# Convolution, memory, causal and grouped-query attention blocks with feed-forward layers

A Trainium2 kernel in raw Bass, and a series of changes to it. Each change is traced through the code, then its result is given.

The kernel runs 512 tokens through a gated convolution with memory attention, a causal attention block, two feed-forward layers and two grouped-query layers. SP streams weight units into four `raw` slots; ScalarE and GpSimd split each unit into `w_hi` and `w_lo`, and TensorE accumulates three products per slice into PSUM banks. Activations are split into `xs_hi` by ScalarE and `xs_lo` by VectorE, which also computes the inverse norms, most convolution taps and the softmax bookkeeping. Each engine runs its own program, and counting semaphores such as `unit_used`, `acc_free`, `split_hi` and `split_lo` order every hand-over of a buffer or bank.

## The inputs

The reference program's inputs, by name, type and shape:

~~~text
x: float32 [1, 512, 1024]
mem: float32 [1, 256, 1024]
g_mix: float32 [2, 1024]
w_in_a: float32 [1, 1024, 1792]
b_glu: float32 [1, 1536]
w_dw_a: float32 [1, 31, 768]
b_dw_a: float32 [1, 768]
ln_g: float32 [1, 768]
ln_b: float32 [1, 768]
g_kv: float32 [1024]
w_kvf: float32 [1024, 1548]
b_f: float32 [12]
w_in_b: float32 [1, 1024, 1024]
g_mem: float32 [1024]
w_mem_kv: float32 [2, 1024, 512]
w_out: float32 [2, 1024, 1024]
g_ffn: float32 [2, 1024]
w_up: float32 [2, 1024, 5632]
w_dw_f: float32 [2, 3, 5632]
b_dw_f: float32 [2, 5632]
w_down: float32 [2, 2816, 1024]
g_final: float32 [1024]
w_in_2: float32 [2, 1024, 2816]
w_out_2: float32 [2, 1024, 1024]
pre_g_2: float32 [2, 1024]
post_g_2: float32 [2, 1024]
ln_a_g_2: float32 [2, 512]
ln_a_b_2: float32 [2, 512]
spatial_w_2: float32 [2, 8, 128, 128]
spatial_b_2: float32 [2, 8, 128]
q_norm_g_2: float32 [2, 64]
k_norm_g_2: float32 [2, 64]
~~~

## The kernel

This version passes the check below. Parts that the changes do not touch are left out, as marked.

~~~python
from contextlib import ExitStack
import concourse.bass as bass
from concourse import mybir
P = 128
T = 512
TM = 256
D = 1024
KT = D // P
HD = 64
MIX = 768
MT = MIX // P
CW = 31
PE_TAPS = 8
DVE_TAPS = CW - PE_TAPS
ROOT_BITS = float(0x5F3759DF)
DFF = 2816
FT = DFF // P
QT = T // P
UNIT = KT * P
SLOTS = 4
AHEAD = SLOTS - 1
N_FOX = 12
N_MEM = 4
N_GQA = 8
DA = 512
AT = DA // P
RMS_EPS = 1e-6
LN_EPS = 1e-5
EPS_2 = 1e-6
NEG = -1e30
UP_UNITS = 2 * FT
DOWN_PER_TILE = 3
DOWN_UNITS = DOWN_PER_TILE * KT
U_GLU = 0
U_QM0 = U_GLU + 2 * MT
U_MEM = U_QM0 + 2
# ... lines 37 to 39 left out
U_KVF = U_DN0 + DOWN_UNITS
U_Q = U_KVF + 2 * MT + 1
# ... lines 42 to 47 left out
UNITS = U_IN2 + 2 * L2_UNITS
def accs_before(u):
    n = u
    for first in (U_DN0, U_DN1):
        inside = min(max(u - first, 0), DOWN_UNITS)
        n -= inside - inside // DOWN_PER_TILE
    return n
PARAMS = {}
# ... lines 56 to 66 left out
N_PARAMS = _place_params()
class Tally:
    def __init__(self, sem, engine):
        self.sem, self.engine, self.n, self.at = sem, engine, 0, 0
    def did(self, ins):
        self.n += 1
        ins.then_inc(self.sem, 1)
        return ins
    def wait(self):
        self.engine.wait_ge(self.sem, self.at + self.n)
    def link(self, ins):
        self.did(ins)
        self.wait()
def two_blocks(nc, wstream, xT, memT, params, consts, rope, wsT, sbT, out):
    f32, f32r, bf16 = mybir.dt.float32, mybir.dt.float32r, mybir.dt.bfloat16
    i32 = mybir.dt.int32
    ALU = mybir.AluOpType
    ACT = mybir.ActivationFunctionType
    AX = mybir.AxisListType
    MUL, ADD, SUB = ALU.mult, ALU.add, ALU.subtract
    ctx = ExitStack()
    with ctx:
# ... lines 89 to 113 left out
        chan_sum = put("chan_sum", [P, T], f32, fs_at)
        rstd_ln = put("rstd_ln", [P, T], f32, fs_at + (T + 8) * 4)
        rstd = put("rstd", [P, T], f32)
        sq_sum = put("sq_sum", [P, T], f32)
        mem_kv1 = put("mem_kv1", [P, 4, TM], f32)
# ... lines 119 to 144 left out
        def col(name, k=0):
            return par[:, PARAMS[name] + k:PARAMS[name] + k + 1]
# ... lines 147 to 149 left out
        take = region()
        memx = take("memx", [P, KT, TM])
        mem_hi = take("mem_hi", [P, KT, TM], f32r)
        mem_lo = take("mem_lo", [P, KT, TM], f32r)
        glu = take("glu", [P, MT, T + CW - 1])
        conv = take("conv", [P, MT, T])
        qm0 = take("qm0", [P, 2, T])
        mem_kv0 = take("mem_kv0", [P, 4, TM])
        vm0 = take("vm0", [P, 2, TM])
        pt0 = [take(f"pt0_{i}", [P, 2, T]) for i in range(2)]
        sqm = [take(f"sqm{i}", [P, TM]) for i in range(2)]
        sqm_sum = take("sqm_sum", [P, TM])
# ... lines 162 to 190 left out
        def o_sb(m):
            return pt2[m // QT][:, m % QT, :]
        bank = [ctx.enter_context(nc.psum_tensor(f"bank{i}", [P, T], f32)) for i in range(8)]
# ... lines 194 to 199 left out
        def sem(name):
            return ctx.enter_context(nc.semaphore(name))
# ... lines 202 to 212 left out
        split_hi = sem("split_hi")
        split_lo = sem("split_lo")
        squared = sem("squared")
        sq_added = sem("sq_added")
# ... lines 217 to 223 left out
        act_did = sem("act_did")
        memsplit_hi = sem("memsplit_hi")
        memsplit_lo = sem("memsplit_lo")
        x_normed = sem("x_normed")
        mem_normed = sem("mem_normed")
        glu_ok = sem("glu_ok")
        diag_ok = sem("diag_ok")
        conv_up = sem("conv_up")
        conv_down = sem("conv_down")
        s_sum = sem("s_sum")
        s_norm = sem("s_norm")
        s_act = sem("s_act")
        s_cent = sem("s_cent")
        vt_up = sem("vt_up")
        vt_down = sem("vt_down")
        at_s = sem("at_s")
        at_max = sem("at_max")
        at_exp = sem("at_exp")
        at_inv = sem("at_inv")
        at_p = sem("at_p")
        at_t = sem("at_t")
        at_pt = sem("at_pt")
        at_o = sem("at_o")
        f_act = sem("f_act")
        f_done = sem("f_done")
        tap_mid = sem("tap_mid")
        tap0 = sem("tap0")
        taps = sem("taps")
        silu_g = sem("silu_g")
        h_mul = sem("h_mul")
        h_hi = sem("h_hi")
        h_lo = sem("h_lo")
        q_sq = sem("q_sq")
        q_gain = sem("q_gain")
        rot_up = sem("rot_up")
        rope_ok = sem("rope_ok")
        ga_silu = sem("ga_silu")
        gb_silu = sem("gb_silu")
        tok_up = sem("tok_up")
        tok_down = sem("tok_down")
        z_up = sem("z_up")
        ya_ok = sem("ya_ok")
        yb_ok = sem("yb_ok")
        out_done = sem("out_done")
        class Attention:
            pass
        attentions = []
        def attention(name, heads, causal, q_of, k_of, v_of, pt, keys, gates, tile0, read):
            a = Attention()
            a.name, a.heads, a.causal, a.pt, a.keys, a.gates, a.tile0 = name, heads, causal, pt, keys, gates, tile0
            a.q_of, a.k_of, a.v_of = q_of, k_of, v_of
            a.n = heads * QT
            a.i0 = sum(b.n for b in attentions)
            a.p0 = sum(b.heads // 2 for b in attentions)
            a.read = read
            attentions.append(a)
            return a
        def half(h):
            return slice(HD * (h % 2), HD * (h % 2) + HD)
        def mem_attention(name, qm, kv, vm, pt, read):
            return attention(
                name, N_MEM, False,
                lambda h, qt: qm[half(h), h // 2, qt * P:(qt + 1) * P],
                lambda h, nk: kv[half(h), h // 2, 0:nk],
                lambda h, kt: vm[:, kt, h * HD:(h + 1) * HD], pt, TM, None, MT, read)
        (SP_A, SP_YA, SP_F0, SP_KV, SP_Q, SP_YF, SP_F1, SP_C0, SP_YC0, SP_C1, SP_YC1) = range(11)
        att_m0 = mem_attention("m0", qm0, mem_kv0, vm0, pt0, lambda p: (split_lo, KT * SP_YA + p + 1))
        att_f = attention(
            "fox", N_FOX, True,
            lambda h, qt: qf[half(h), h // 2, qt * P:(qt + 1) * P],
            lambda h, nk: kf[half(h), h // 2, 0:nk],
            lambda h, kt: vf[:, kt, h * HD:(h + 1) * HD], pt1, T, fl[3], 0,
            lambda p: (split_lo, KT * SP_YF + p + 1))
        att_m1 = mem_attention("m1", qm1, mem_kv1, vm1, pt1, lambda p: (split_lo, KT * SP_YF + MT + p + 1))
        att_g = [attention(
            f"gqa{l}", N_GQA, False,
            lambda h, qt: qk[half(h), h // 2, qt * P:(qt + 1) * P],
            lambda h, nk: qk[half(h), 4, 0:nk],
            lambda h, kt: vtok[:, kt, HD * (h % 2):HD * (h % 2) + HD], pt2, T, None, AT,
            lambda p, l=l: (yb_ok, AT * l + p + 1)) for l in range(2)]
        def keys_of(a, qt):
            return (qt + 1) * P if a.causal else a.keys
        NORMS = [("x", KT, D, RMS_EPS), ("mem", KT, D, RMS_EPS), ("ln", MT, MIX, LN_EPS), ("f0", KT, D, RMS_EPS),
                 ("b", KT, D, RMS_EPS), ("f1", KT, D, RMS_EPS), ("fin", KT, D, RMS_EPS)]
        for l in range(2):
            NORMS += [(f"pre{l}", KT, D, EPS_2), (f"ln{l}", AT, DA, EPS_2), (f"post{l}", KT, D, EPS_2)]
        norm_at = {}
        count = 0
        for n, (name, tiles, _, _) in enumerate(NORMS):
            norm_at[name] = (n, count)
            count += tiles
        STATS = ["x", "mem", "ln", "f0", "b", "f1", "fin", "pre0", "qk0", "ln0", "post0", "pre1", "qk1", "ln1", "post1"]
        stat_no = {name: i for i, name in enumerate(STATS)}
        cast_no = {}
        count = 0
        for name in STATS:
            cast_no[name] = count
# ... lines 321 to 325 left out
        def _(sp):
# ... lines 327 to 330 left out
            for u in range(SLOTS):
                sp.dma_start(raw[u][:], wstream[u]).then_inc(unit_in[u], 16)
                if u == 1:
                    sp.dma_start(memx[:], memT).then_inc(mem_in, 16)
            groups = UNITS // SLOTS
            with sp.Fori(1, groups) as g:
# ... lines 337 to 347 left out
        def _(pool):
            def low(s, u):
                pool.wait_ge(unit_hi, u + 1)
                nc.gpsimd.tensor_tensor(w_lo[s][:].rearrange("p k c -> p (k c)"), raw[s][:],
                                        w_hi[s][:].rearrange("p k c -> p (k c)").bitcast(f32),
                                        SUB).then_inc(unit_lo, 1)
            def scale_probs(a):
                for i in range(a.n):
# ... lines 356 to 360 left out
            def lows(first, end):
# ... lines 362 to 367 left out
                for u in range(first, end):
                    low(u % SLOTS, u)
            lows(0, U_OUT0 + AHEAD)
            scale_probs(att_m0)
            lows(U_OUT0 + AHEAD, U_OUT1 + AHEAD)
            scale_probs(att_f)
            scale_probs(att_m1)
            lows(U_OUT1 + AHEAD, U_IN2 + IN2_UNITS + AHEAD)
            scale_probs(att_g[0])
            lows(U_IN2 + IN2_UNITS + AHEAD, U_IN2 + L2_UNITS + IN2_UNITS + AHEAD)
            scale_probs(att_g[1])
            lows(U_IN2 + L2_UNITS + IN2_UNITS + AHEAD, UNITS)
        @block.scalar
        def _(act):
            A = nc.scalar.activation
            own = Tally(act_did, act)
            def high(u, g=0):
                s = u % SLOTS
                if u >= SLOTS:
                    act.wait_ge(unit_used, g * SLOTS + (u - SLOTS + 1))
                act.wait_ge(unit_in[s], g * 16 + (u // SLOTS + 1) * 16)
                A(w_hi[s][:].rearrange("p k c -> p (k c)"), raw[s][:], ACT.Copy).then_inc(unit_hi, 1)
            def high_for(step):
                u = step + AHEAD
                if u < UNITS:
                    high(u)
            def split(no, gain, source, ready=None):
                for k in range(KT):
# ... lines 396 to 399 left out
            def square(name, k, source):
                base = norm_at[name][1]
                if base + k >= 2:
                    act.wait_ge(sq_added, base + k - 1)
                A(sq[(base + k) % 2][:], source, ACT.Square).then_inc(squared, 1)
            def residual(first, name):
                for m in range(KT):
                    high_for(first + m)
                    act.wait_ge(acc_free, accs_before(first + m) + 1)
                    square(name, m, x[:, m, :])
            def attend(a, hook):
                pairs = a.heads // 2
                for i in range(a.n + 6):
                    if i < a.n:
                        nk = keys_of(a, i % QT)
                        b = a.i0 + i
                        act.wait_ge(at_max, b + 1)
                        if b >= 3:
                            act.wait_ge(at_t, b - 2)
                        A(prob[b % 3][:, 0:nk], b_s[b % 4][:, 0:nk], ACT.Exp, bias=nmax[:, b % 4:b % 4 + 1],
                          accum_out=rsum[:, b % 4:b % 4 + 1]).then_inc(at_exp, 1)
                    if i >= 13 and (i - 13) % 8 == 0 and (i - 13) // 8 < pairs:
                        hook((i - 13) // 8)
            def out_high(a):
                def hook(p):
                    act.wait_ge(at_o, 2 * (a.p0 + p) + 2)
                    A(xs_hi[:, a.tile0 + p, :], b_o[(a.p0 + p) % 2][:], ACT.Copy).then_inc(split_hi, 1)
                return hook
            def values_down(no, dst, src_bank):
                act.wait_ge(vt_up, no + 1)
                A(dst, src_bank, ACT.Copy).then_inc(vt_down, 1)
            def ffn(l, up, dn, name):
                acc0 = accs_before(up)
                pairs0 = l * FT
                w0, b0 = PARAMS[f"w_dw_f{l}"], PARAMS[f"b_dw_f{l}"]
                with act.Fori(0, FT // 2) as g:
                    for j in range(2):
                        u = up + 2 * j
                        for e in range(2):
                            high(u + e + AHEAD, g)
                        pair = g * 2 + j
                        n = g * 2 + (pairs0 + j)
                        for e, (src, dst) in enumerate(((u_g, t_g), (u_v, t_v))):
                            act.wait_ge(acc_free, g * 4 + (acc0 + 2 * j + e + 1))
                            if e == 0:
                                act.wait_ge(h_lo, n + (l + 1))
                            ch = pair + e * FT
                            A(dst[:], src[:, 2:T + 2], ACT.Identity, scale=par[:, bass.ds(ch * 3 + (w0 + 2), 1)],
                              bias=par[:, bass.ds(ch + b0, 1)]).then_inc(tap0, 1)
                        act.wait_ge(taps, n * 2 + 1)
                        A(t_g[:], t_g[:], ACT.Silu).then_inc(silu_g, 1)
                        act.wait_ge(h_mul, n + 1)
                        A(hid_hi[:, pair, :], t_g[:], ACT.Copy).then_inc(h_hi, 1)
                for m in range(KT):
                    for c in range(DOWN_PER_TILE):
                        high_for(dn + m * DOWN_PER_TILE + c)
                    act.wait_ge(acc_free, accs_before(dn) + m + 1)
                    square(name, m, x[:, m, :])
            act.wait_ge(params_in, 16)
            for k in range(KT):
                if k % 4 == 0:
                    act.wait_ge(x_in[k // 4], 16)
                square("x", k, x[:, k, :])
            for u in range(AHEAD):
                high(u)
            for k in range(KT):
                act.wait_ge(x_normed, k + 1)
                A(xs_hi[:, k, :], x_norm[k % 2][:], ACT.Copy).then_inc(split_hi, 1)
            act.wait_ge(consts_in, 16)
            A(ident_b[:], ident, ACT.Copy).then_inc(consts_b, 1)
            A(mask_b[:], mask, ACT.Copy).then_inc(consts_b, 1)
            def conv_share(t):
                act.wait_ge(conv_up, t + 1)
                A(conv[:, t, :], b_s[2 + t % 2][:], ACT.Identity, bias=col("b_dw_a", t)).then_inc(conv_down, 1)
            for t in range(MT):
                high_for(2 * t)
                act.wait_ge(unit_used, 2 * t + 1)
                A(glu[:, t, CW - 1:], acc[0][:], ACT.Identity, bias=col("b_glu", t)).then_inc(acc_free, 1)
                if t:
                    conv_share(t - 1)
                for tap in range(PE_TAPS):
                    ins = A(diag[:, tap, :], ident, ACT.Copy, scale=col("w_dw_a", t * CW + DVE_TAPS + tap))
                ins.then_inc(diag_ok, 1)
                high_for(2 * t + 1)
                act.wait_ge(unit_used, 2 * t + 2)
                if t >= 2:
                    act.wait_ge(glu_ok, t - 1)
                A(gate[t % 2][:], acc[1][:], ACT.Sigmoid, bias=col("b_glu", MT + t)).then_inc(acc_free, 1)
                if t == 3:
                    act.wait_ge(mem_in, 16)
                    for k in range(KT):
                        act.wait_ge(sq_added, norm_at["mem"][1] + k - 1)
                        A(sqm[k % 2][:], memx[:, k, :], ACT.Square).then_inc(squared, 1)
                if t == 5:
                    for k in range(KT):
                        act.wait_ge(mem_normed, k + 1)
                        A(mem_hi[:, k, :], memx[:, k, :], ACT.Copy).then_inc(memsplit_hi, 1)
            for j in range(2):
                high_for(U_QM0 + j)
                act.wait_ge(unit_used, U_QM0 + j + 1)
                A(qm0[:, j, :], acc[j % 2][:], ACT.Copy, scale=HD ** -0.5).then_inc(acc_free, 1)
                if j == 0:
                    conv_share(MT - 1)
            for j in range(8):
                high_for(U_MEM + j)
                act.wait_ge(unit_used, U_MEM + j + 1)
                dst = mem_kv0 if j < 4 else mem_kv1
                A(dst[:, j % 4, :], acc[j % 2][:, 0:TM], ACT.Copy).then_inc(acc_free, 1)
                if j == 4:
                    for t in range(MT):
                        act.wait_ge(s_cent, t + 1)
                        square("ln", t, conv[:, t, :])
            for t in range(2):
                values_down(VT_M0 + t, vm0[:, :, t * P:(t + 1) * P],
                            b_vt[t][:, 0:TM].rearrange("p (k c) -> p k c", c=P))
            attend(att_m0, out_high(att_m0))
            for t in range(MT):
                act.wait_ge(s_norm, t + 1)
                own.link(A(conv[:, t, :], conv[:, t, :], ACT.Silu, scale=col("ln_g", t), bias=col("ln_b", t)))
                A(xs_hi[:, t, :], conv[:, t, :], ACT.Copy).then_inc(split_hi, 1)
            residual(U_OUT0, "f0")
            split(SP_F0, "g_ffn0", lambda k: x[:, k, :])
            ffn(0, U_UP0, U_DN0, "b")
            split(SP_KV, "g_kv", lambda k: x[:, k, :])
            for j in range(2 * MT + 1):
                high_for(U_KVF + j)
# ... lines 526 to 529 left out
            act.wait_ge(unit_used, U_Q)
            split(SP_Q, "g_mix1", lambda k: x[:, k, :])
            F = slice(0, N_FOX)
            act.wait_ge(acc_free, accs_before(U_Q))
# ... lines 534 to 545 left out
            residual(U_OUT1, "f1")
            split(SP_F1, "g_ffn1", lambda k: x[:, k, :])
            ffn(1, U_UP1, U_DN1, "fin")
            for l in range(2):
# ... lines 550 to 560 left out
                for j in range(IN2_UNITS):
# ... lines 562 to 569 left out
                    if j == 11:
                        for t in range(AT):
                            act.wait_ge(s_cent, MT + AT * l + t + 1)
                            square(f"ln{l}", t, va[:, t, :])
                    if j == 15:
                        for t in range(AT):
# ... lines 576 to 591 left out
                def gated_high(p):
                    act.wait_ge(yb_ok, AT * l + p + 1)
                    A(xs_hi[:, AT + p, :], gb[:, p, :], ACT.Copy).then_inc(split_hi, 1)
# ... lines 595 to 600 left out
        def _(dve):
            V = nc.vector
            own = Tally(dve_did, dve)
            def take_acc(u, a):
                dve.wait_ge(unit_used, u + 1)
                return acc[a % 2]
            def scaled(dst, u, width=T, by=None, factor=None, bank=None):
                src = take_acc(u, accs_before(u))
                if bank is not None:
                    src = bank
                by = rstd if by is None else by
                p = dst.shape[0]
                if factor is None:
# ... lines 614 to 617 left out
            def split(no, gain, source, ready=None):
                for k in range(KT):
                    dve.wait_ge(split_hi, KT * no + k + 1)
                    kw = 1.0 if gain is None else col(gain, k)
                    V.scalar_tensor_tensor(out=xs_lo[:, k, :], in0=source(k), scalar=kw,
                                           in1=xs_hi[:, k, :].bitcast(f32), op0=MUL, op1=SUB).then_inc(split_lo, 1)
            def add_square(name, k, first_waits=True):
                base = norm_at[name][1]
                dve.wait_ge(squared, base + k + 1)
                src = sq[(base + k) % 2][:]
                if k == 0:
                    V.tensor_copy(sq_sum[:], src).then_inc(sq_added, 1)
                else:
                    dve.wait_ge(sq_added, base + k)
                    V.tensor_tensor(sq_sum[:], sq_sum[:], src, ADD).then_inc(sq_added, 1)
            def invert(name):
                n = stat_no[name]
                if name[:2] == "qk":
                    w, channels, eps = 40, HD, EPS_2
                else:
                    w = QT
                    _, _, channels, eps = NORMS[norm_at[name][0]]
                if name == "mem":
                    w = 2
                dve.wait_ge(stat_up, n + 1)
                if n:
                    dve.wait_ge(cast_up, cast_no[name])
                m, r, t = small_m[:, 0:w], small[:, 0:w], small_t[:, 0:w]
                own.link(V.tensor_scalar(m, b_stat[:, 0:w], 1.0 / channels, eps, MUL, ADD))
                own.link(V.tensor_scalar(t.bitcast(i32), m.bitcast(i32), 1, None, ALU.arith_shift_right))
                own.link(V.tensor_scalar(r.bitcast(i32), t.bitcast(i32), -1.0, ROOT_BITS, MUL, ADD))
                for step in range(3):
                    own.link(V.scalar_tensor_tensor(out=t, in0=r, scalar=-0.5, in1=r, op0=MUL, op1=MUL))
                    own.link(V.tensor_tensor(t, t, m, MUL))
                    ins = V.scalar_tensor_tensor(out=r, in0=t, scalar=1.5, in1=r, op0=ADD, op1=MUL)
                    if step < 2:
                        own.link(ins)
                ins.then_inc(stat_inv, 1)
            def spread(name, dst, width=T):
                dve.wait_ge(cast_up, cast_no[name] + 1)
                V.tensor_copy(dst[:, 0:width], b_cast[:, 0:width]).then_inc(cast_down, 1)
                dve.wait_ge(cast_down, cast_no[name] + 1)
# ... lines 660 to 665 left out
            def attend(a, hook):
                pairs = a.heads // 2
                for i in range(a.n + 6):
                    if i < a.n:
                        nk = keys_of(a, i % QT)
                        b = a.i0 + i
                        dve.wait_ge(at_s, b + 1)
                        if b >= 4:
                            dve.wait_ge(at_exp, b - 3)
                        V.tensor_reduce(nmax[:, b % 4:b % 4 + 1], b_s[b % 4][:, 0:nk], AX.X, ALU.max,
                                        negate=True).then_inc(at_max, 1)
                    if 1 <= i <= a.n:
                        b = a.i0 + i - 1
                        dve.wait_ge(at_exp, b + 1)
                        if b >= 4:
                            dve.wait_ge(at_p, b - 3)
                        V.reciprocal(rinv[:, b % 4:b % 4 + 1], rsum[:, b % 4:b % 4 + 1]).then_inc(at_inv, 1)
                    if 2 <= i <= a.n + 1:
                        j = i - 2
                        h, qt = j // QT, j % QT
                        nt = keys_of(a, qt) // P
                        b = a.i0 + j
                        dve.wait_ge(at_t, b + 1)
                        if qt == 0 and h >= 2:
                            dve.wait_ge(at_o, 2 * a.p0 + h - 1)
                        V.tensor_copy(a.pt[h % 2][:, 0:nt, qt * P:(qt + 1) * P],
                                      b_t[b % 2][:, 0:nt * P].rearrange("p (k q) -> p k q", q=P)).then_inc(at_pt, 1)
                    if i >= 13 and (i - 13) % 8 == 0 and (i - 13) // 8 < pairs:
                        hook((i - 13) // 8)
            def out_low(a, no):
                def hook(p):
                    k = a.tile0 + p
                    nth = p if no == SP_YA else k
                    dve.wait_ge(split_hi, KT * no + nth + 1)
                    V.tensor_tensor(xs_lo[:, k, :], b_o[(a.p0 + p) % 2][:], xs_hi[:, k, :].bitcast(f32),
                                    SUB).then_inc(split_lo, 1)
                return hook
            def ffn(l, up, dn, name):
# ... lines 704 to 709 left out
                with dve.Fori(0, FT // 2) as g:
                    for j in range(2):
                        pair = g * 2 + j
                        n = g * 2 + (pairs0 + j)
                        for e, dst in enumerate((u_g, u_v)):
                            dve.wait_ge(unit_used, g * 4 + (up + 2 * j + e + 1))
                            V.tensor_tensor(dst[:, 2:T + 2], acc[(acc0 + e) % 2][:], rstd[:], MUL).then_inc(acc_free, 1)
                        for e, (src, dst) in enumerate(((u_g, t_g), (u_v, t_v))):
                            ch = pair + e * FT
# ... lines 719 to 730 left out
                        V.tensor_tensor(hid_lo[:, pair, :], t_g[:], hid_hi[:, pair, :].bitcast(f32),
                                        SUB).then_inc(h_lo, 1)
                for m in range(KT):
                    dve.wait_ge(unit_used, dn + (m + 1) * DOWN_PER_TILE)
# ... lines 735 to 737 left out
            def layer_norm(name, base, src, n):
                dve.wait_ge(sum_up, base[0] + 1)
                for t in range(n):
                    V.scalar_tensor_tensor(out=src[:, t, :], in0=b_vt[1][:], scalar=-1.0 / (n * P), in1=src[:, t, :],
                                           op0=MUL, op1=ADD).then_inc(s_cent, 1)
            def partial_sum(src, n, last):
                own.link(V.tensor_tensor(chan_sum[:], src[:, 0, :], src[:, 1, :], ADD))
                for t in range(2, n):
                    if t < n - 1:
                        own.link(V.tensor_tensor(chan_sum[:], chan_sum[:], src[:, t, :], ADD))
                    else:
                        V.tensor_tensor(chan_sum[:], chan_sum[:], src[:, t, :], ADD).then_inc(s_sum, 1)
            dve.wait_ge(params_in, 16)
            dve.wait_ge(x_in[0], 16)
            dve.wait_ge(x_in[1], 16)
            for t in range(MT):
                own.did(V.memset(glu[:, t, 0:CW - 1], 0.0))
            for k in range(KT):
                add_square("x", k)
            invert("x")
            spread("x", rstd)
            for k in range(KT + 1):
                if k < KT:
                    if k >= 2:
                        dve.wait_ge(split_lo, k - 1)
                    V.scalar_tensor_tensor(out=x_norm[k % 2][:], in0=x[:, k, :], scalar=col("g_mix0", k), in1=rstd[:],
                                           op0=MUL, op1=MUL).then_inc(x_normed, 1)
                if k:
                    dve.wait_ge(split_hi, k)
                    V.tensor_tensor(xs_lo[:, k - 1, :], x_norm[(k - 1) % 2][:], xs_hi[:, k - 1, :].bitcast(f32),
                                    SUB).then_inc(split_lo, 1)
            def mem_low(k):
                dve.wait_ge(memsplit_hi, k + 1)
                V.tensor_tensor(mem_lo[:, k, :], memx[:, k, :], mem_hi[:, k, :].bitcast(f32),
                                SUB).then_inc(memsplit_lo, 1)
            def conv_finish(t):
                own.wait()
                dve.wait_ge(conv_down, t + 1)
                own.link(V.tensor_tensor(conv[:, t, :], conv[:, t, :], chain[0][:], ADD))
                own.link(V.tensor_tensor(conv[:, t, :], conv[:, t, :], chain[1][:], ADD))
                if t == 0:
                    own.link(V.tensor_copy(chan_sum[:], conv[:, 0, :]))
                elif t < MT - 1:
                    own.link(V.tensor_tensor(chan_sum[:], chan_sum[:], conv[:, t, :], ADD))
                else:
                    V.tensor_tensor(chan_sum[:], chan_sum[:], conv[:, t, :], ADD).then_inc(s_sum, 1)
            def conv_tile(t):
                dve.wait_ge(acc_free, 2 * t + 2)
                V.tensor_tensor(glu[:, t, CW - 1:], glu[:, t, CW - 1:], gate[t % 2][:], MUL).then_inc(glu_ok, 1)
                if t:
                    conv_finish(t - 1)
                if t == MT - 1:
                    for k in range(KT):
                        mem_low(k)
                dve.wait_ge(glu_ok, t + 1)
                for tap in range(DVE_TAPS):
                    c = chain[tap % 2][:]
                    window, weight = glu[:, t, tap:tap + T], col("w_dw_a", t * CW + tap)
                    if tap < 2:
                        own.did(V.tensor_scalar(c, window, weight, None, MUL))
                    else:
                        dve.wait_ge(dve_did, own.n - 1)
                        own.did(V.scalar_tensor_tensor(out=c, in0=window, scalar=weight, in1=c, op0=MUL, op1=ADD))
            for t in range(MT):
                conv_tile(t)
                if t == 2:
                    for k in range(KT):
                        base = norm_at["mem"][1]
                        dve.wait_ge(squared, base + k + 1)
                        if k == 0:
                            V.tensor_copy(sqm_sum[:], sqm[k % 2][:]).then_inc(sq_added, 1)
                        else:
                            dve.wait_ge(sq_added, base + k)
                            V.tensor_tensor(sqm_sum[:], sqm_sum[:], sqm[k % 2][:], ADD).then_inc(sq_added, 1)
                if t == 3:
                    invert("mem")
                if t == 4:
                    spread("mem", rstd_m, TM)
                    for k in range(KT):
                        V.scalar_tensor_tensor(out=memx[:, k, :], in0=memx[:, k, :], scalar=col("g_mem", k),
                                               in1=rstd_m[:], op0=MUL, op1=MUL).then_inc(mem_normed, 1)
            conv_finish(MT - 1)
            layer_norm("ln", (0,), conv, MT)
            for t in range(MT):
                add_square("ln", t)
            invert("ln")
            spread("ln", rstd)
            attend(att_m0, out_low(att_m0, SP_YA))
            for t in range(MT + 2):
                if t < MT:
                    V.tensor_tensor(conv[:, t, :], conv[:, t, :], rstd[:], MUL).then_inc(s_norm, 1)
                if t >= 2:
                    dve.wait_ge(split_hi, KT * SP_YA + t + 1)
                    V.tensor_tensor(xs_lo[:, t - 2, :], conv[:, t - 2, :], xs_hi[:, t - 2, :].bitcast(f32),
                                    SUB).then_inc(split_lo, 1)
            residual(U_OUT0, "f0")
            split(SP_F0, "g_ffn0", lambda k: x[:, k, :])
            invert("f0")
            spread("f0", rstd)
            ffn(0, U_UP0, U_DN0, "b")
            split(SP_KV, "g_kv", lambda k: x[:, k, :])
            invert("b")
            spread("b", rstd)
            for t in range(MT):
                scaled(kf[:, t, :], U_KVF + t)
            for t in range(MT):
                if t >= 2:
                    dve.wait_ge(vt_up, VT_F + t - 1)
                scaled(vst[t % 2][:], U_KVF + MT + t)
            F = slice(0, N_FOX)
            scaled(fl[0][F, :], U_KVF + 2 * MT)
            dve.wait_ge(acc_free, accs_before(U_Q))
            own.link(V.tensor_scalar(fl[2][F, :], fl[0][F, :], par[F, PARAMS["b_f"]:PARAMS["b_f"] + 1], 0.0,
                                     ADD, ALU.min))
            split(SP_Q, "g_mix1", lambda k: x[:, k, :])
            dve.wait_ge(f_act, 3)
            own.link(V.tensor_tensor(fl[0][F, :], fl[1][F, :], fl[2][F, :], SUB))
            own.link(V.memset(fl[2][F, :], 1.0))
            V.tensor_tensor_scan(fl[3][F, :], fl[2][F, :], fl[0][F, :], 0.0, MUL, ADD).then_inc(f_done, 1)
# ... lines 857 to 862 left out
            residual(U_OUT1, "f1")
            split(SP_F1, "g_ffn1", lambda k: x[:, k, :])
            invert("f1")
            spread("f1", rstd)
            ffn(1, U_UP1, U_DN1, "fin")
            invert("fin")
            spread("fin", rstd)
            def enter(l, update):
                for k in range(KT + 1):
                    if k < KT:
                        update(k)
                    if k > 0 and l < 2:
                        j = k - 1
                        dve.wait_ge(split_hi, KT * (SP_C0, SP_C1)[l] + j + 1)
                        V.scalar_tensor_tensor(out=xs_lo[:, j, :], in0=x[:, j, :], scalar=col(f"pre_g{l}", j),
                                               in1=xs_hi[:, j, :].bitcast(f32), op0=MUL, op1=SUB).then_inc(split_lo, 1)
                        add_square(f"pre{l}", j)
            def final_norm(k):
                V.scalar_tensor_tensor(out=x[:, k, :], in0=x[:, k, :], scalar=col("g_final", k), in1=rstd[:],
                                       op0=MUL, op1=MUL).then_inc(x_new, 1)
            enter(0, final_norm)
            for l in range(2):
                u0 = U_IN2 + l * L2_UNITS
                a0 = accs_before(u0)
                invert(f"pre{l}")
                spread(f"pre{l}", rstd)
                dve.wait_ge(l2_in, 48 + 32 * l)
                for j in range(IN2_UNITS):
# ... lines 891 to 911 left out
                    if j == 10:
                        layer_norm(f"ln{l}", (1 + l,), va, AT)
                    if j == 11:
                        for t in range(AT):
                            add_square(f"ln{l}", t)
                    if j == 12:
                        invert(f"ln{l}")
                    if j == 14:
                        spread(f"ln{l}", rstd_ln)
                        for t in range(AT):
                            V.tensor_tensor(va[:, t, :], va[:, t, :], rstd_ln[:], MUL).then_inc(s_norm, 1)
                    if 15 <= j < 19:
                        t = j - 15
# ... lines 925 to 934 left out
                for t in range(AT):
                    dve.wait_ge(split_hi, KT * no + t + 1)
                    V.tensor_tensor(xs_lo[:, t, :], ua[:, t, :], xs_hi[:, t, :].bitcast(f32), SUB).then_inc(split_lo, 1)
                def low(p):
                    dve.wait_ge(split_hi, KT * no + AT + p + 1)
                    V.tensor_tensor(xs_lo[:, AT + p, :], gb[:, p, :], xs_hi[:, AT + p, :].bitcast(f32),
                                    SUB).then_inc(split_lo, 1)
                def gated(p):
                    dve.wait_ge(at_o, 2 * (att_g[l].p0 + p) + 2)
# ... lines 944 to 954 left out
                invert(f"post{l}")
                spread(f"post{l}", rstd)
                def post(k):
                    own.link(V.scalar_tensor_tensor(out=o_sb(k), in0=o_sb(k), scalar=col(f"post_g{l}", k), in1=rstd[:],
                                                    op0=MUL, op1=MUL))
                    V.tensor_tensor(x[:, k, :], x[:, k, :], o_sb(k), ADD).then_inc(x_new, 1)
                enter(l + 1, post)
        @block.tensor
        def _(pe):
            MM = nc.tensor.matmul
            def products(dst, slot, k, hi, lo, start, stop):
                MM(dst, w_hi[slot][:, k, :], hi, start=start, stop=False)
                MM(dst, w_hi[slot][:, k, :], lo, start=False, stop=False)
                return MM(dst, w_lo[slot][:, k, :], hi, start=False, stop=stop)
            def unit(u, a, hi=xs_hi, lo=xs_lo, width=T, first=None, hook=None, g=0, first_sem=None, lead=0):
# ... lines 970 to 973 left out
                for k in range(KT):
                    if first is not None:
                        pe.wait_ge(split_lo if first_sem is None else first_sem, first + min(k + lead, KT - 1) + 1)
                    last = products(acc[a % 2][:, 0:width], slot, k, hi[:, k, :], lo[:, k, :], k == 0, k == KT - 1)
                    if k == 3 and hook is not None:
                        hook()
                last.then_inc(unit_used, 1)
            def enter_layer(u, a, first, name):
# ... lines 982 to 984 left out
                for k in range(KT):
                    pe.wait_ge(split_lo, first + k + 1)
                    for e in range(2):
                        last = products(acc[(a + e) % 2][:], (u + e) % SLOTS, k, xs_hi[:, k, :], xs_lo[:, k, :],
# ... lines 989 to 1025 left out
            def attend(a):
                def scores(i):
                    b = a.i0 + i
                    h, qt = i // QT, i % QT
                    nk = keys_of(a, qt)
                    if b >= 4:
                        pe.wait_ge(at_exp, b - 3)
                    dst = b_s[b % 4][:, 0:nk]
                    last = MM(dst, a.q_of(h, qt), a.k_of(h, nk), start=True, stop=not a.causal)
                    if a.causal:
                        MM(dst, ident[0:N_FOX, h:h + 1].to_broadcast([N_FOX, P]), a.gates[0:N_FOX, 0:nk],
                           start=False, stop=False)
                        last = MM(b_s[b % 4][:, nk - P:nk], ident_b[:], mask_b[:], start=False, stop=True)
                    last.then_inc(at_s, 1)
                def transposes(i):
                    b = a.i0 + i
                    pe.wait_ge(at_p, b + 1)
                    if b >= 2:
                        pe.wait_ge(at_pt, b - 1)
                    for k in range(keys_of(a, i % QT) // P):
                        last = nc.tensor.transpose(b_t[b % 2][:, k * P:(k + 1) * P],
                                                   prob[b % 3][:, k * P:(k + 1) * P], ident)
                    last.then_inc(at_t, 1)
                def output(h):
                    p = a.p0 + h // 2
                    pe.wait_ge(at_pt, a.i0 + QT * (h + 1))
                    if h % 2 == 0 and p >= 2:
                        pair = p - 2
                        b = [c for c in attentions if c.p0 <= pair][-1]
                        s, v = b.read(pair - b.p0)
                        pe.wait_ge(s, v)
                    nt = a.keys // P
                    for k in range(nt):
                        q0 = k * P if a.causal else 0
                        last = MM(b_o[p % 2][half(h), q0:T], a.v_of(h, k), a.pt[h % 2][:, k, q0:T],
                                  start=(k == 0), stop=(k == nt - 1))
                    last.then_inc(at_o, 1)
                for i in range(3):
                    scores(i)
                for i in range(a.n):
                    transposes(i)
                    if i + 3 < a.n:
                        scores(i + 3)
                    if i % QT == 1 and i > QT:
                        output(i // QT - 1)
                output(a.heads - 1)
            def ffn(l, up, dn, name, no):
                a0 = accs_before(up)
                for j in range(4):
                    hook = None
                    if j == 0:
                        hook = lambda: stat(name)
                    if j == 1:
                        hook = lambda: cast(name)
                    unit(up + j, a0 + j, first=KT * no if j == 0 else None, hook=hook)
                with pe.Fori(1, UP_UNITS // 4) as g:
# ... lines 1082 to 1130 left out
            pe.wait_ge(vt_down, VT_M0 + 2)
            pe.wait_ge(cast_down, cast_no["ln"] + 1)
            attend(att_m0)
            pe.wait_ge(at_exp, att_m0.i0 + att_m0.n)
            for m in range(KT):
                unit(U_OUT0 + m, accs_before(U_OUT0 + m), first=KT * SP_YA if m == 0 else None, lead=KT - MT)
# ... lines 1137 to 1155 left out
            pe.wait_ge(at_exp, att_m1.i0 + att_m1.n)
            pe.wait_ge(split_lo, KT * (SP_YF + 1))
            for m in range(KT):
                unit(U_OUT1 + m, accs_before(U_OUT1 + m))
# ... lines 1160 to 1162 left out
            for l in range(2):
# ... lines 1164 to 1230 left out
                pe.wait_ge(acc_free, a0 + IN2_UNITS)
                pe.wait_ge(cast_down, cast_no[f"ln{l}"] + 1)
                pe.wait_ge(ya_ok, AT * (l + 1))
                attend(att_g[l])
                pe.wait_ge(at_exp, att_g[l].i0 + att_g[l].n)
                pe.wait_ge(split_lo, KT * ((SP_YC0, SP_YC1)[l] + 1))
                for m in range(KT):
                    unit(u0 + IN2_UNITS + m, a0 + IN2_UNITS + m)
# ... lines 1239 to 1247 left out
def _pairs(w, first, second):
    import numpy as np
    a, b = _tiles(w[:, first]), _tiles(w[:, second])
    return np.stack([a, b], 1).reshape(-1, P, UNIT)
def _heads_by_pair(n_groups_first):
    return [c for t in range(4) for h in (t, t + 4) for c in range(h * HD, (h + 1) * HD)]
# ... lines 1254 to 1273 left out
def _params(a):
# ... lines 1275 to 1283 left out
    for l in range(2):
# ... lines 1285 to 1292 left out
        put(f"qn{l}", np.tile(a["q_norm_g_2"][l], 2))
        put(f"kn{l}", np.tile(a["k_norm_g_2"][l], 2))
# ... lines 1295 to 1326 left out
def kernel(**inputs):
# ... lines 1328 to 1343 left out
    aps = {k: nc.dram_tensor(k, v.shape, mybir.dt.from_np(v.dtype), kind="ExternalInput").ap()
           for k, v in arrays.items()}
    out = nc.dram_tensor("out", (P, KT, T), mybir.dt.float32, kind="ExternalOutput").ap()
# ... lines 1347 to 1350 left out
~~~

## The check

Each version is built for the chip and then run in the instruction-level simulator with its race detector on. The run must end, and the outputs must be finite and agree with the reference within bounds. A version can fail by a data race (a PSUM bank conflict among them), a semaphore race, a deadlock, NaN or inf, wrong values, a read of memory that it has not written, or a refusal by the build. The simulator fills memory that was never written with NaN and refuses most reads of bytes that still belong to an earlier tile.

## Change 1, to the kernel above

~~~diff
--- before.py
+++ after.py
@@ -257,8 +257,10 @@
         q_gain = sem("q_gain")
         rot_up = sem("rot_up")
         rope_ok = sem("rope_ok")
+        q_ok = sem("q_ok")
         ga_silu = sem("ga_silu")
         gb_silu = sem("gb_silu")
+        ua_ok = sem("ua_ok")
         tok_up = sem("tok_up")
         tok_down = sem("tok_down")
         z_up = sem("z_up")
@@ -460,8 +462,8 @@
                 if k % 4 == 0:
                     act.wait_ge(x_in[k // 4], 16)
                 square("x", k, x[:, k, :])
-            for u in range(AHEAD):
-                high(u)
+                if k in (1, 3, 5):
+                    high(k // 2)
             for k in range(KT):
                 act.wait_ge(x_normed, k + 1)
                 A(xs_hi[:, k, :], x_norm[k % 2][:], ACT.Copy).then_inc(split_hi, 1)
@@ -786,9 +788,6 @@
                 V.tensor_tensor(glu[:, t, CW - 1:], glu[:, t, CW - 1:], gate[t % 2][:], MUL).then_inc(glu_ok, 1)
                 if t:
                     conv_finish(t - 1)
-                if t == MT - 1:
-                    for k in range(KT):
-                        mem_low(k)
                 dve.wait_ge(glu_ok, t + 1)
                 for tap in range(DVE_TAPS):
                     c = chain[tap % 2][:]
@@ -798,6 +797,10 @@
                     else:
                         dve.wait_ge(dve_did, own.n - 1)
                         own.did(V.scalar_tensor_tensor(out=c, in0=window, scalar=weight, in1=c, op0=MUL, op1=ADD))
+            def mem_low(k):
+                dve.wait_ge(memsplit_hi, k + 1)
+                V.tensor_tensor(mem_lo[:, k, :], memx[:, k, :], mem_hi[:, k, :].bitcast(f32),
+                                SUB).then_inc(memsplit_lo, 1)
             for t in range(MT):
                 conv_tile(t)
                 if t == 2:
@@ -816,6 +819,8 @@
                     for k in range(KT):
                         V.scalar_tensor_tensor(out=memx[:, k, :], in0=memx[:, k, :], scalar=col("g_mem", k),
                                                in1=rstd_m[:], op0=MUL, op1=MUL).then_inc(mem_normed, 1)
+                    for k in range(KT):
+                        mem_low(k)
             conv_finish(MT - 1)
             layer_norm("ln", (0,), conv, MT)
             for t in range(MT):
~~~

The change moves the `mem_low` calls from `conv_tile` to the end of the `t == 4` step, defines `mem_low` a second time, interleaves the first `high` calls with the x squares, and adds semaphores `q_ok` and `ua_ok`. Two things are to be checked: whether ScalarE can raise `memsplit_hi` without anything VectorE issues after those calls, and whether `high`'s `unit_in` waits can be met between the squares.

ScalarE raises `memsplit_hi` in its `t == 5` step, once each copy has `mem_normed` at `k + 1`, which VectorE raises in the loop just above the new calls. Earlier in that step stand `unit_used` 11 and 12, `glu_ok` 4 from `conv_tile(3)`, and `conv_up` 5 for tile 4, whose product `conv_tile(4)` made. VectorE's next product waits for `acc_free` 12, which ScalarE's `gate` write raises ahead of these copies. ScalarE therefore gets through while VectorE stands in `mem_low`. The second definition has the same body and is bound before the loop; `conv_tile` calls it no more, so each `mem_lo` slice is written once and `memsplit_lo` ends at 8.

`high(k // 2)` runs for units 0, 1 and 2. With `u < SLOTS` it skips the `unit_used` wait and needs only `unit_in[s]` at 16, from `sp.dma_start(raw[u][:], wstream[u])`, issued in a loop with no wait. The squares around it need `sq_added`, raised by `add_square` after `squared`, so both streams advance. `unit_hi` counts units in the same order, and `high_for(0)` follows with unit 3.

Verdict: it passes the check.

Result: the version passed the check.

## Change 2, on top of change 1

This one passes the check and is taken as given; a later change starts from it.

~~~diff
--- before.py
+++ after.py
@@ -768,10 +768,6 @@
                     dve.wait_ge(split_hi, k)
                     V.tensor_tensor(xs_lo[:, k - 1, :], x_norm[(k - 1) % 2][:], xs_hi[:, k - 1, :].bitcast(f32),
                                     SUB).then_inc(split_lo, 1)
-            def mem_low(k):
-                dve.wait_ge(memsplit_hi, k + 1)
-                V.tensor_tensor(mem_lo[:, k, :], memx[:, k, :], mem_hi[:, k, :].bitcast(f32),
-                                SUB).then_inc(memsplit_lo, 1)
             def conv_finish(t):
                 own.wait()
                 dve.wait_ge(conv_down, t + 1)
~~~

## Change 3, on top of change 2

~~~diff
--- before.py
+++ after.py
@@ -822,7 +822,7 @@
             for t in range(MT):
                 add_square("ln", t)
             invert("ln")
-            spread("ln", rstd)
+            spread("ln", rstd_ln)
             attend(att_m0, out_low(att_m0, SP_YA))
             for t in range(MT + 2):
                 if t < MT:
~~~

The change makes `spread("ln", ...)` write its result to `rstd_ln` in place of `rstd` in the first block's layer norm. Two things are to be checked: whether the bytes of `rstd_ln`, placed from `fs_at`, hold nothing live at that point, and whether the multiply of `conv[:, t, :]` that raises `s_norm` reads the buffer holding the "ln" statistic.

`chan_sum` is put at `fs_at` and takes `T * 4`, or 2048, bytes per partition. `rstd_ln` is put at `fs_at + (T + 8) * 4`, 2080 bytes further on, so the two do not overlap. The sum in `chan_sum` has also been used by then, since `layer_norm` has centred `conv` and the squares follow it. This place does not decide the outcome.

`spread("ln", rstd_ln)` copies `b_cast` into `rstd_ln` and raises `cast_down`, so every wait on that count is still met. The multiply after `attend` is unchanged: `V.tensor_tensor(conv[:, t, :], conv[:, t, :], rstd[:], MUL)`. The printed write that last filled `rstd` is `spread("x", rstd)`; the "mem" statistic went to `rstd_m`.

All six centred `conv` tiles are thus scaled by the inverse root mean square of the 1024 input channels, where the inverse deviation of the 768 convolution channels belongs. ScalarE applies `ln_g`, `ln_b` and `ACT.Silu` to that, and the result enters `xs_hi` and `xs_lo` for `U_OUT0`. The engines run to the end with wrong values.

Verdict: it gives wrong values.

Result: the version gave wrong values.

~~~text
output 0 (1, 512, 1024): relative error 6.476e-01 (under 2e-2 is asked for); farthest at (0, 0, 952): -4.047455787658691 for 2.6099750995635986
~~~

## Change 4, to the kernel above

~~~diff
--- before.py
+++ after.py
@@ -257,8 +257,10 @@
         q_gain = sem("q_gain")
         rot_up = sem("rot_up")
         rope_ok = sem("rope_ok")
+        q_ok = sem("q_ok")
         ga_silu = sem("ga_silu")
         gb_silu = sem("gb_silu")
+        ua_ok = sem("ua_ok")
         tok_up = sem("tok_up")
         tok_down = sem("tok_down")
         z_up = sem("z_up")
@@ -287,7 +289,7 @@
                 lambda h, nk: kv[half(h), h // 2, 0:nk],
                 lambda h, kt: vm[:, kt, h * HD:(h + 1) * HD], pt, TM, None, MT, read)
         (SP_A, SP_YA, SP_F0, SP_KV, SP_Q, SP_YF, SP_F1, SP_C0, SP_YC0, SP_C1, SP_YC1) = range(11)
-        att_m0 = mem_attention("m0", qm0, mem_kv0, vm0, pt0, lambda p: (split_lo, KT * SP_YA + p + 1))
+        att_m0 = mem_attention("m0", qm0, mem_kv0, vm0, pt0, lambda p: (split_lo, KT * SP_YA + MT + p + 1))
         att_f = attention(
             "fox", N_FOX, True,
             lambda h, qt: qf[half(h), h // 2, qt * P:(qt + 1) * P],
~~~

The change raises the `split_lo` value that `att_m0`'s `read` returns by `MT` and declares unused semaphores `q_ok` and `ua_ok`. Two things are to be checked: whether `split_lo` can reach the new value before TensorE's `output` waits on it, without needing work behind that wait, and whether that value still implies `out_low` has finished reading the `b_o` bank to be overwritten.

The input split raises `split_lo` to 8. On VectorE, `attend(att_m0, out_low(att_m0, SP_YA))` then raises it to 9 and 10, and the loop `for t in range(MT + 2):` adds six more, up to 16. The new `read` gives `8 + 6 + p + 1`, which is 15 and 16. `output` uses it only when `p >= 2`, and `att_m0` owns pairs 0 and 1, so the two waits fall in the causal attention's first two pairs. TensorE already needs 16 before those: its first `U_OUT0` unit waits for `8 + min(k + 2, 7) + 1`, which is 16 from `k = 5` on. The causal attention's queries and keys come from still later units, so the increments need nothing behind the new waits.

Pair 2 overwrites `b_o[0]` and pair 3 `b_o[1]`. `out_low` reads these banks in the operations that raise counts 9 and 10, each after `split_hi` 9 or 10 from `out_high`'s read. Count 16 takes in every increment made before the `U_OUT0` outputs exist, those two among them, and TensorE has already waited for it, so both reads are done.

Verdict: it passes the check.

Result: the version passed the check.
